# A change to a kernel

A Trainium2 kernel in Tile. Each change is traced through the code before it is run; then its result is given, and at the end why.

## The inputs

From the reference program:

~~~python
D_MODEL = 1024
BATCH = 1
SEQ = 1024
DEPTH = 1
CHUNK = 64
D_MIX = 2 * D_MODEL
SSD_WIDTH = D_MIX // 2
SSD_HEAD_DIM = 64
SSD_HEADS = SSD_WIDTH // SSD_HEAD_DIM
SSD_GROUPS = 2
SSD_HPG = SSD_HEADS // SSD_GROUPS
SSD_STATE = 128
SSD_CONV = 4
SSD_CONV_CH = SSD_WIDTH + 2 * SSD_GROUPS * SSD_STATE
SC_WIDTH = D_MIX - SSD_WIDTH
SC_GROUP_DIM = 64
SC_GROUPS = SC_WIDTH // SC_GROUP_DIM
SC_CONV = 3
IN_COLS = SSD_WIDTH + SSD_CONV_CH + SSD_HEADS + 3 * SC_WIDTH
N_EXPERT_GROUPS = 4
EXPERTS_PER_GROUP = 8
N_EXPERTS = N_EXPERT_GROUPS * EXPERTS_PER_GROUP
TOP_K_IN_GROUP = 2
D_FF_EXPERT = D_MODEL // 2
EXPERT_BLOCK = 128
EPS = 1e-6
kernel_name = "hymba_ssd_shortconv_hiermoe_layer"
_drawn_inputs = setup_inputs
def setup_inputs(seed: int = 0) -> dict:
    key = jax.random.key(seed)
    ks = jax.random.split(key, 24)
    f32 = jnp.float32
    def nrm(k, shape, scale):
        return jax.random.normal(k, shape, f32) * scale
    x = nrm(ks[0], (BATCH, SEQ, D_MODEL), 1.0)
    norm_mix = 1.0 + nrm(ks[1], (DEPTH, D_MODEL), 0.02)
    w_in = nrm(ks[2], (DEPTH, D_MODEL, IN_COLS), D_MODEL ** -0.5)
    ssd_conv_w = nrm(ks[3], (DEPTH, SSD_CONV, SSD_CONV_CH), SSD_CONV ** -0.5)
    ssd_conv_b = nrm(ks[4], (DEPTH, SSD_CONV_CH), 0.01)
    dt0 = jnp.exp(jax.random.uniform(ks[5], (DEPTH, SSD_HEADS), f32,
                                     minval=math.log(1e-3), maxval=math.log(1e-1)))
    dt_bias = dt0 + jnp.log(-jnp.expm1(-dt0))
    a_log = jnp.log(jax.random.uniform(ks[6], (DEPTH, SSD_HEADS), f32, minval=1.0, maxval=16.0))
    d_skip = 1.0 + nrm(ks[7], (DEPTH, SSD_HEADS), 0.1)
    ssd_norm = 1.0 + nrm(ks[8], (DEPTH, SSD_WIDTH), 0.02)
    sc_conv_w = nrm(ks[9], (DEPTH, SC_CONV, SC_WIDTH), SC_CONV ** -0.5)
    sc_norm = 1.0 + nrm(ks[10], (DEPTH, SC_WIDTH), 0.02)
    w_out = nrm(ks[11], (DEPTH, D_MIX, D_MODEL), D_MIX ** -0.5)
    norm_ffn = 1.0 + nrm(ks[12], (DEPTH, D_MODEL), 0.02)
    w_router_group = nrm(ks[13], (DEPTH, D_MODEL, N_EXPERT_GROUPS), D_MODEL ** -0.5)
    w_router_expert = nrm(ks[14], (DEPTH, N_EXPERT_GROUPS, D_MODEL, EXPERTS_PER_GROUP), D_MODEL ** -0.5)
    w_gate = nrm(ks[15], (DEPTH, N_EXPERTS, D_MODEL, D_FF_EXPERT), D_MODEL ** -0.5)
    w_up = nrm(ks[16], (DEPTH, N_EXPERTS, D_MODEL, D_FF_EXPERT), D_MODEL ** -0.5)
    w_down = nrm(ks[17], (DEPTH, N_EXPERTS, D_FF_EXPERT, D_MODEL), D_FF_EXPERT ** -0.5)
    final_norm = 1.0 + nrm(ks[18], (D_MODEL,), 0.02)
    return {"x": x, "norm_mix": norm_mix, "w_in": w_in, "ssd_conv_w": ssd_conv_w,
            "ssd_conv_b": ssd_conv_b, "dt_bias": dt_bias, "a_log": a_log, "d_skip": d_skip,
            "ssd_norm": ssd_norm, "sc_conv_w": sc_conv_w, "sc_norm": sc_norm, "w_out": w_out,
            "norm_ffn": norm_ffn, "w_router_group": w_router_group,
            "w_router_expert": w_router_expert, "w_gate": w_gate, "w_up": w_up,
            "w_down": w_down, "final_norm": final_norm}
def setup_inputs(seed=0):
    import zlib
    import numpy as np
    out = dict(_drawn_inputs(seed))
    spreads = {}
    factors = {'ssd_conv_b': 4.485,
     'ssd_norm': 2.924,
     'sc_norm': 2.709,
     'norm_ffn': 2.813,
     'final_norm': 2.902}
    for name, (base, spread) in spreads.items():
        noise = np.random.default_rng([zlib.crc32(name.encode()), seed]).standard_normal(out[name].shape)
        drawn = base * np.exp(spread * noise) if base else spread * noise
        out[name] = __import__('jax').numpy.asarray(drawn.astype(out[name].dtype))
    for name, factor in factors.items():
        out[name] = (out[name] * factor).astype(out[name].dtype)
    return out
~~~

## The kernel

This version passes the check below.

~~~python
from contextlib import ExitStack
import concourse.bass as bass
import concourse.tile as tile
from concourse import mybir
from concourse._compat import with_exitstack
F32 = mybir.dt.float32
FR = mybir.dt.float32r
BF = mybir.dt.bfloat16
I32 = mybir.dt.int32
AF = mybir.ActivationFunctionType
OP = mybir.AluOpType
AX = mybir.AxisListType
P = 128
T = 1024
D = 1024
TB = 512
NT = 4
KD = D // P
H = 16
HP = 64
NE = 32
NG = 4
EG = 8
FF = 512
CAP = 96
NX = T * 2 // CAP
EPS = 1e-6
BIG = 1e30
FAR = float(1 << 20)
@with_exitstack
def layer(ctx: ExitStack, tc: tile.TileContext, x, norm_mix, w_in, ssd_conv_w, ssd_conv_b, dt_bias,
          a_log, d_skip, ssd_norm, sc_conv_w, sc_norm, w_out, norm_ffn, w_router_group,
          w_router_expert, w_gate, w_up, w_down, final_norm, out):
    nc = tc.nc
    x, out = x[0], out[0]
    w_in, w_out = w_in[0], w_out[0]
    w_gate, w_up, w_down = w_gate[0], w_up[0], w_down[0]
    cst = ctx.enter_context(tc.tile_pool(name="cst", bufs=1))
    rg = ctx.enter_context(tc.tile_pool(name="rg", bufs=1))
    tk = ctx.enter_context(tc.tile_pool(name="tk", bufs=4))
    ps = ctx.enter_context(tc.tile_pool(name="ps", bufs=1, space=bass.MemoryType.PSUM))
    dr = ctx.enter_context(tc.tile_pool(name="dr", bufs=1, space=bass.MemoryType.DRAM))
    ctx.enter_context(tc.manual_schedule())
    def C(shape, name, dt=F32):
        return cst.tile(shape, dt, name=name)
    def region(tag, shape, dt=F32):
        return rg.tile(shape, dt, name=tag, tag=tag)
    def temp():
        return tk.tile([P, 512], F32, name="tk")
    def junk():
        return tk.tile([P, D], BF, name="junk", tag="tk")
    def acc_bank():
        return ps.tile([P, 512], F32, name="acc", bufs=4)
    def sd_bank():
        return ps.tile([P, 512], F32, name="sd", bufs=3)
    def sm_bank():
        return ps.tile([P, 512], F32, name="sm")
    def row_bcast(ap, n, parts=P):
        return bass.AP(tensor=ap.tensor, offset=ap.offset, ap=[[0, parts], [1, n]])
    act, dve, pe, pool, sp = nc.scalar, nc.vector, nc.tensor, nc.gpsimd, nc.sync
    def copy_a(o, i, scale=1.0):
        act.activation(o, i, AF.Copy, scale=scale)
    def stt(o, a, s, b, op0, op1):
        dve.scalar_tensor_tensor(o, a, s, b, op0=op0, op1=op1)
    def tt(o, a, b, op):
        dve.tensor_tensor(o, a, b, op=op)
    def inv_root(o, i, n):
        act.activation(o, i, AF.Sqrt, bias=eps[:o.shape[0]], scale=1.0 / n)
        dve.reciprocal(o, o)
    acT_d = dr.tile([2 * 64, P], F32, name="acT_d")
    rb_d = dr.tile([2 * 16, TB], F32, name="rb_d")
    hg_d = dr.tile([T, D], F32, name="hg_d")
    acc_d = dr.tile([T, D], F32, name="acc_d")
    X = {}
    def load_x(h, tag):
        t = region(tag, [P, NT, D])
        for i in range(NT):
            sp.dma_start(t[:, i], x[h * TB + i * P:h * TB + (i + 1) * P, :])
        return t
    X[0] = load_x(0, "SC")
    prow = temp()
    prow = prow[:, :P]
    for o, n, src in ((0, 8, norm_mix), (8, 48, ssd_conv_w), (56, 12, ssd_conv_b), (68, 8, ssd_norm),
                      (76, 24, sc_conv_w), (100, 8, sc_norm), (108, 8, norm_ffn)):
        act.dma_start(prow[o:o + n, :], bass.AP(tensor=src.tensor, offset=src.offset, ap=[[P, n], [1, P]]))
    WR = region("WR", [P, 2, 2048])
    W = [region(f"W{i}", [P, 2, 1024], FR) for i in range(4)]
    blocks, loads = [], []
    def add_blocks(kind, h, js, w, c0, r0):
        for j in js:
            if kind == "dt" or j % 2 == 0:
                loads.append((w[r0:r0 + D, c0 + j * P:c0 + j * P + (P if kind == "dt" else 2 * P)], KD))
            blocks.append((kind, h, j, len(loads) - 1, 0 if kind == "dt" else j % 2))
    for h in range(2):
        add_blocks("dt", h, [0], w_in, 2560, 0)
        add_blocks("xbc", h, range(12), w_in, 1024, 0)
        for p in range(4):
            for kind, c0 in (("c", 3600), ("v", 4624), ("b", 2576)):
                add_blocks(kind, h, (2 * p, 2 * p + 1), w_in, c0, 0)
        for j in range(8):
            if j % 2 == 0:
                loads.append((w_in[j % 4 * 256:j % 4 * 256 + 512, j // 4 * 512:j // 4 * 512 + 512], 4))
            blocks.append(("z", h, j, len(loads) - 1, j % 2))
        for j0 in (0, 4):
            add_blocks("s", h, range(j0, j0 + 4), w_out, 0, 1024)
            add_blocks("d", h, range(j0, j0 + 4), w_out, 0, 0)
    NB = len(blocks)
    HB = NB // 2
    def load_w(s):
        if s < len(loads):
            src, k = loads[s]
            n = k * src.shape[1]
            sp.dma_start(WR[:, s % 2, 0:n].rearrange("p (k c) -> p k c", k=k), src.rearrange("(k p) c -> p k c", p=P))
    def raw_w(b):
        kind, _, _, s, c = blocks[b]
        if kind == "z":
            return WR[:, s % 2, c * 1024:(c + 1) * 1024]
        if kind == "dt":
            return WR[:, s % 2, 0:1024].rearrange("p (k c) -> p k c", k=KD)[:, :, 0:H]
        return WR[:, s % 2].rearrange("p (k c) -> p k c", k=KD)[:, :, c * P:(c + 1) * P]
    def split_w(b, copy=copy_a):
        if b < NB:
            kind = blocks[b][0]
            o = [W[b % 4][:, i] for i in range(2)]
            if kind == "dt":
                v = o[0].rearrange("p (k c) -> p k c", k=KD)
                o = [v[:, :, 0:H], v[:, :, H:2 * H]]
            elif kind != "z":
                o = [t.rearrange("p (k c) -> p k c", k=KD) for t in o]
            copy(o[0], raw_w(b))
            tt(o[1], raw_w(b), o[0].bitcast(F32), OP.subtract)
    load_w(0)
    load_w(1)
    dtb = C([P, H], "dtb")
    av = C([P, H], "av")
    dsk = C([P, H], "dsk")
    act.dma_start(dtb, row_bcast(dt_bias, H))
    act.dma_start(av, row_bcast(a_log, H))
    act.dma_start(dsk, row_bcast(d_skip, H))
    jp = tk.tile([P, P], I32, name="jp", tag="tk")
    pool.iota(jp, pattern=[[1, P]], base=0, channel_multiplier=-1)
    ident = C([P, P], "ident")
    dve.tensor_scalar(ident, jp, 0.0, None, op0=OP.is_equal)
    upper = C([P, P], "upper")
    dve.tensor_scalar(upper, jp, 0.0, None, op0=OP.is_ge)
    strict = C([P, P], "strict", BF)
    dve.tensor_scalar(strict, jp, 0.0, None, op0=OP.is_gt)
    ones = C([P, P], "ones")
    pool.memset(ones, 1.0)
    sel = temp()[:, 0:P]
    pool.memset(sel, 0.0)
    pool.memset(sel[0:64, 0:P:18], 1.0)
    pool.memset(sel[64:P, 1:P:18], 1.0)
    selw = C([P, P], "selw", FR)
    dve.tensor_copy(selw, sel)
    eps = C([P, 1], "eps")
    pool.memset(eps, EPS)
    hist = C([P, 12, 3], "hist")
    schist = C([P, 8, 2], "schist")
    S = C([P, D], "S")
    dtt = C([P, 64], "dtt")
    adt = C([P, 64], "adt")
    ac = C([P, 64], "ac")
    eac = C([P, 64], "eac")
    dec = C([P, 64], "dec")
    wdt = C([P, 64], "wdt")
    ssx = C([P, 8], "ssx")
    rsx = C([P, 8], "rsx")
    ssz = C([P, 8], "ssz")
    rsz = C([P, 8], "rsz")
    ssh = C([P, NT, 8], "ssh")
    rsh = C([P, 8], "rsh")
    wr2 = C([P, KD, 72], "wr2", FR)
    g2 = C([P, D], "g2")
    lg = C([P, NT, 36], "lg")
    pc = C([P, 116], "pc")
    def PC(i):
        return pc[:, i:i + 1]
    def prep_stats(h, i):
        act.activation(junk(), X[h][:, i], AF.Square, accum_out=ssx[:, h * 4 + i:h * 4 + i + 1])
    def prep_root(h, a, b):
        s = slice(h * 4 + a, h * 4 + b)
        inv_root(rsx[:, s], ssx[:, s], D)
    def prep_scale(h, i):
        dve.tensor_scalar(X[h][:, i], X[h][:, i], rsx[:, h * 4 + i:h * 4 + i + 1], None, op0=OP.mult)
    def halves(o, k, pt, scale):
        copy_a(o[:, 0, k], pt, scale=scale)
        stt(o[:, 1, k], pt, scale, o[:, 0, k].bitcast(F32), OP.mult, OP.subtract)
    def transpose_in(src, k, o, scale):
        pt = sd_bank()
        for i in range(NT):
            pe.transpose(pt[:, i * P:(i + 1) * P], src[:, i, k * P:(k + 1) * P], ident)
        halves(o, k, pt, scale)
    XT, XB, Y, SC, SCT, SST = {}, {}, {}, {}, {}, {}
    TA_IN = ("TA", "TB")
    for i in range(NT):
        prep_stats(0, i)
        prep_root(0, i, i + 1)
        prep_scale(0, i)
        if i == 0:
            pt = sd_bank()
            pe.transpose(pt[:, 0:116], prow[0:116, :], ident[0:116, 0:116])
            dve.tensor_copy(pc, pt[:, 0:116])
    act.activation(av, av, AF.Exp)
    dve.tensor_scalar(av, av, -1.0, None, op0=OP.mult)
    XT[0] = region(TA_IN[0], [P, 2, KD, TB], FR)
    for k in range(KD):
        transpose_in(X[0], k, XT[0], PC(k))
        if k == 0:
            split_w(0)
            load_w(2)
        if k == 3:
            split_w(1)
        if k == 5:
            split_w(2)
    todo, U = {}, {}
    def at(n, f, *a):
        todo.setdefault(n, []).append((f, a))
    def mm_block(o, b, t, start, stop):
        w = W[b % 4].rearrange("p s (k c) -> p s k c", k=KD)
        for k in range(KD):
            pe.matmul(o, w[:, 0, k], t[:, 0, k], start=start and k == 0, stop=False)
            pe.matmul(o, w[:, 0, k], t[:, 1, k], start=False, stop=False)
            pe.matmul(o, w[:, 1, k], t[:, 0, k], start=False, stop=stop and k == KD - 1)
    def mm_dt(o, b, t, k):
        w = W[b % 4][:, 0].rearrange("p (k c) -> p k c", k=KD)[:, k, 0:2 * H]
        for s in range(2):
            pe.matmul(o[0:2 * H, :], w, t[:, s, k], start=k == 0 and s == 0, stop=k == KD - 1 and s == 1)
    def mm_z(o, b, t, u):
        w = W[b % 4].rearrange("p s (k c) -> p s k c", k=2)
        for i in range(NT):
            c = slice(i * P, (i + 1) * P)
            for q in range(2):
                k = 2 * u + q
                pe.matmul(o[i], t[:, 0, k, c], w[:, 0, q], start=k == 0, stop=False)
                pe.matmul(o[i], t[:, 0, k, c], w[:, 1, q], start=False, stop=False)
                pe.matmul(o[i], t[:, 1, k, c], w[:, 0, q], start=False, stop=k == KD - 1)
    def dt_post(h, j, pt):
        U["dt"] = temp()
        dve.tensor_copy(U["dt"][0:2 * H, :], pt[0:2 * H, :])
    def dt_turn(h):
        t = U.pop("dt")
        pt = sd_bank()
        for i in range(NT):
            pe.transpose(pt[:, i * 2 * H:(i + 1) * 2 * H], t[0:2 * H, i * P:(i + 1) * P], ident[0:2 * H, 0:2 * H])
        dt_soft(h, pt)
    def b64(t):
        return t[:, None, :].to_broadcast([P, NT, H])
    def v64(t):
        return t.rearrange("p (c h) -> p c h", c=NT)
    def dt_soft(h, pt):
        dts = temp()
        dt1, dt2, dt3 = (dts[:, i * 64:(i + 1) * 64] for i in range(3))
        pv = pt[:, :128].rearrange("p (c h) -> p c h", c=NT)
        tt(v64(dt1), pv[:, :, 0:H], b64(dtb), OP.add)
        tt(v64(dt1), v64(dt1), pv[:, :, H:2 * H], OP.add)
        stt(dt2, dt1, -1.0, dt1, OP.mult, OP.min)
        act.activation(dt2, dt2, AF.Exp)
        dve.tensor_scalar(dt3, dt2, 1.0, None, op0=OP.add)
        act.activation(dtt, dt3, AF.Ln)
        dve.tensor_scalar(dt3, dt3, -1.0, None, op0=OP.add)
        dve.tensor_scalar(adt, dt3, 0.0, None, op0=OP.is_equal)
        tt(dt3, dt3, adt, OP.add)
        dve.reciprocal(dt3, dt3)
        tt(dt3, dt3, dt2, OP.mult)
        tt(dtt, dtt, dt3, OP.mult)
        tt(adt, adt, dt2, OP.mult)
        tt(dtt, dtt, adt, OP.add)
        dve.tensor_scalar(dt1, dt1, 0.0, None, op0=OP.max)
        tt(dtt, dtt, dt1, OP.add)
        tt(v64(adt), v64(dtt), b64(av), OP.mult)
    CUM = {}
    def cum_mm(h):
        pt = CUM[h] = sd_bank()
        pe.matmul(pt[:, 0:64], upper, adt, start=True, stop=True)
        pe.matmul(pt[:, 64:128], ones, adt, start=True, stop=True)
        pe.matmul(pt[0:64, 128:256], adt, upper, start=True, stop=True)
    def cum_out(h):
        pt = CUM.pop(h)
        acT = temp()[0:64, 0:P]
        dve.tensor_copy(acT, pt[0:64, 128:256])
        pool.dma_start(acT_d[h * 64:(h + 1) * 64, :], acT)
        dve.tensor_copy(ac, pt[:, 0:64])
        tt(wdt, pt[:, 64:128], ac, OP.subtract)
        act.activation(eac, pt[:, 0:64], AF.Exp)
        act.activation(dec, pt[:, 64:128], AF.Exp)
        act.activation(wdt, wdt, AF.Exp)
        tt(wdt, wdt, dtt, OP.mult)
    def xbc_post(h, i, pt):
        o = XB[h][:, i]
        def w(q):
            return PC(8 + q * 12 + i)
        act.activation(o, pt, AF.Identity, bias=PC(56 + i), scale=w(3))
        for s in (1, 2, 3):
            stt(o[:, s:], pt[:, :TB - s], w(3 - s), o[:, s:], OP.mult, OP.add)
        if h == 0:
            dve.tensor_copy(hist[:, i], pt[:, TB - 3:])
        else:
            for s in (1, 2, 3):
                stt(o[:, :s], hist[:, i, 3 - s:], w(3 - s), o[:, :s], OP.mult, OP.add)
        LATE.append(o)
    LATE = []
    def xbc_silu():
        while LATE:
            o = LATE.pop()
            act.activation(o, o, AF.Silu)
    CSB = {}
    def c_post(h, j, pt):
        CSB[j] = temp()
        copy_a(CSB[j], pt)
    def v_post(h, j, pt):
        t = U["cv"][:, j % 2]
        if h == 1:
            dve.tensor_copy(t[:, 0:2], schist[:, j])
        tt(t[:, 2:], pt, CSB.pop(j), OP.mult)
        if h == 0:
            dve.tensor_copy(schist[:, j], t[:, TB:])
        copy_a(SC[h][:, j], t[:, 2:], scale=PC(92 + j))
        stt(SC[h][:, j], t[:, 1:TB + 1], PC(84 + j), SC[h][:, j], OP.mult, OP.add)
        stt(SC[h][:, j], t[:, 0:TB], PC(76 + j), SC[h][:, j], OP.mult, OP.add)
    SQ, SUM = {}, {}
    def parts(t):
        hi, lo = (tk.tile([P, 512], FR, name="part", tag="tk") for _ in range(2))
        copy_a(hi, t)
        tt(lo, t, hi.bitcast(F32), OP.subtract)
        return hi, lo
    def b_post(h, j, pt):
        tt(SC[h][:, j], SC[h][:, j], pt, OP.mult)
        act.activation(pt, SC[h][:, j], AF.Square)
        SQ[j] = parts(pt)
    def sc_sum(h, j):
        if j == 0:
            SUM[h] = sm_bank()
        for s, q in enumerate(SQ.pop(j)):
            pe.matmul(SUM[h][0:16, :], selw[:, j * 16:(j + 1) * 16], q, start=j == 0 and s == 0, stop=j == 7 and s == 1)
    RB = {}
    def sc_root(h):
        gs = temp()[0:16, :]
        inv_root(gs, SUM.pop(h)[0:16, :], 64)
        pool.dma_start(rb_d[h * 16:(h + 1) * 16, :], gs)
        RB[h] = region("P1", [P, KD, TB])
        for s in range(2):
            src = rb_d[h * 16 + s:h * 16 + s + 1, :]
            pool.dma_start(RB[h][s * 64:(s + 1) * 64],
                           bass.AP(tensor=src.tensor, offset=src.offset, ap=[[0, 64], [2 * TB, KD], [1, TB]]))
    def sc_norm_out(h, js):
        if js[0] == 0:
            SCT[h] = region(TA_IN[1 - h], [P, 2, KD, TB], FR)
        for j in js:
            o = SC[h][:, j]
            stt(o, o, PC(100 + j), RB[h][:, j], OP.mult, OP.mult)
            copy_a(SCT[h][:, 0, j], o)
        for j in js:
            tt(SCT[h][:, 1, j], SC[h][:, j], SCT[h][:, 0, j].bitcast(F32), OP.subtract)
    def ssd_seg_load(h, u):
        c, g = divmod(u, 2)
        src = acT_d[h * 64 + c * 16 + g * 8:h * 64 + c * 16 + g * 8 + 8, :]
        pool.dma_start(U["seg"][:, u % 3], row_bcast(src, 8 * P).rearrange("p (h l) -> p h l", h=8))
    def hd(t):
        return t.rearrange("p (h d) -> p h d", h=8)
    def per_head(t, c, g):
        a = t[:, c * H + g * 8:c * H + g * 8 + 8]
        return a[:, :, None].to_broadcast([P, 8, HP])
    def ssd_t(h, u):
        c, g = divmod(u, 2)
        cs = slice(c * P, (c + 1) * P)
        seg = U["seg"][:, u % 3]
        pt, pb = sd_bank(), sd_bank()
        for i in range(4):
            pe.transpose(pt[:, i * P:(i + 1) * P], XB[h][:, g * 4 + i, cs], ident)
        pe.transpose(pb[:, 0:P], XB[h][:, 8 + g, cs], ident)
        pe.matmul(pb[:, P:2 * P], XB[h][:, 8 + g, cs], XB[h][:, 10 + g, cs], start=True, stop=True)
        for r in range(8):
            k = c * H + g * 8 + r
            act.activation(seg[:, r], seg[:, r], AF.Relu, bias=ac[:, k:k + 1], scale=-1.0)
        act.activation(seg, seg, AF.Exp, scale=-1.0)
        U["t", u] = pt, pb
    def ssd_e(h, u):
        c, g = divmod(u, 2)
        pt, pb = U.pop(("t", u))
        w = U["xw"][:, u % 2]
        seg = U["seg"][:, u % 3]
        tt(U["CB"][:, u % 2], pb[:, P:2 * P], upper, OP.mult)
        copy_a(U["Bt"][:, u % 2], pb[:, 0:P])
        tt(seg, seg, U["CB"][:, u % 2][:, None, :].to_broadcast([P, 8, P]), OP.mult)
        tt(hd(w[:, 0]), hd(pt), per_head(dtt, c, g), OP.mult)
        tt(hd(w[:, 1]), hd(pt), per_head(wdt, c, g), OP.mult)
        tt(hd(w[:, 2]), hd(pt), dsk[:, g * 8:g * 8 + 8][:, :, None].to_broadcast([P, 8, HP]), OP.mult)
    def ssd_m(h, u):
        c, g = divmod(u, 2)
        w = U["xw"][:, u % 2]
        seg = U["seg"][:, u % 3]
        yd = sd_bank()
        for r in range(8):
            pe.matmul(yd[:, r * HP:(r + 1) * HP], seg[:, r], w[:, 0, r * HP:(r + 1) * HP], start=True, stop=True)
        yo = None
        if h or c:
            yo = sd_bank()
            pe.matmul(yo, XB[h][:, 10 + g, c * P:(c + 1) * P], S[:, g * 512:(g + 1) * 512], start=True, stop=True)
        st = None
        if not (h and c == NT - 1):
            st = sd_bank()
            pe.matmul(st, U["Bt"][:, u % 2], w[:, 1], start=True, stop=True)
        U["m", u] = yd, yo, st
    def ssd_post(h, u):
        c, g = divmod(u, 2)
        yd, yo, st = U.pop(("m", u))
        w = U["xw"][:, u % 2]
        gsl = slice(g * 512, (g + 1) * 512)
        y = Y[h][:, c, gsl]
        if yo is None:
            tt(y, yd, w[:, 2], OP.add)
            copy_a(S[:, gsl], st)
            return
        tt(hd(y), hd(yo), per_head(eac, c, g), OP.mult)
        tt(y, y, yd, OP.add)
        tt(y, y, w[:, 2], OP.add)
        if st is not None:
            tt(hd(S[:, gsl]), hd(S[:, gsl]), per_head(dec, c, g), OP.mult)
            tt(S[:, gsl], S[:, gsl], st, OP.add)
    def z_post(h, j, pt):
        if j % 4 == 3:
            for i in range(NT):
                zs = temp()
                act.activation(zs, pt[i], AF.Silu)
                y = Y[h][:, i, j // 4 * 512:(j // 4 + 1) * 512]
                tt(y, y, zs, OP.mult)
    def y_norm(h, g):
        s = slice(g * 4, g * 4 + 4)
        sq = junk()
        for i in range(NT):
            act.activation(sq[:, :512], Y[h][:, i, g * 512:(g + 1) * 512], AF.Square,
                           accum_out=ssz[:, g * 4 + i:g * 4 + i + 1])
        inv_root(rsz[:, s], ssz[:, s], 512)
        for i in range(NT):
            y = Y[h][:, i, g * 512:(g + 1) * 512]
            dve.tensor_scalar(y, y, rsz[:, g * 4 + i:g * 4 + i + 1], None, op0=OP.mult)
    def y_out(h, g):
        if g == 0:
            SST[h] = region(TA_IN[h], [P, 2, KD, TB], FR)
        for k in range(g * 4, g * 4 + 4):
            transpose_in(Y[h], k, SST[h], PC(68 + k))
    OUT, HT, LG, XR = {}, {}, {}, {}
    def o_room(h):
        U["ring"] = region("P2", [P, 8, 512])
    def ring(kind, j):
        o, n = ((0, 1), (1, 3), (4, 2), (6, 2))[kind]
        return U["ring"][:, o + j % n]
    def rows(t):
        return t.rearrange("p (i c) -> p i c", i=NT)
    def dram_cols(t, h, j):
        return t[h * TB:(h + 1) * TB, j * P:(j + 1) * P].rearrange("(i p) c -> p i c", p=P)
    def x_load(h, j):
        sp.dma_start(rows(ring(0, j)), dram_cols(x, h, j))
    def x_turn(h, j):
        pt = sd_bank()
        xr = ring(0, j)
        for i in range(NT):
            pe.transpose(pt[:, i * P:(i + 1) * P], xr[:, i * P:(i + 1) * P], ident)
        copy_a(ring(1, j), pt)
    def o_post(h, j, pt):
        tt(ring(1, j), ring(1, j), pt, OP.add)
        if not (h == 1 and j == KD - 1):
            HT[j] = parts(ring(1, j))
    def h_logits(h, j):
        if j == 0:
            LG[h] = sm_bank()
        if h == 1 and j == KD - 1:
            pe.matmul(LG[h][0:72, :], R["wr7"], ring(1, j), start=False, stop=True)
            return
        for s, q in enumerate(HT.pop(j)):
            pe.matmul(LG[h][0:72, :], wr2[:, j], q, start=j == 0 and s == 0, stop=h == 0 and j == KD - 1 and s == 1)
    def h_turn(h, j):
        pt = sd_bank()
        ht = ring(1, j)
        for i in range(NT):
            pe.transpose(pt[:, i * P:(i + 1) * P], ht[:, i * P:(i + 1) * P], ident)
        c = slice(j * P, (j + 1) * P)
        tt(rows(ring(2, j)), rows(pt), g2[:, None, c].to_broadcast([P, NT, P]), OP.mult)
        copy_a(ring(3, j), pt)
        sp.dma_start(dram_cols(hg_d, h, j), rows(ring(2, j)))
        sp.dma_start(dram_cols(acc_d, h, j), rows(ring(3, j)))
    def h_stats(h, j):
        sq = junk()
        for i in range(NT):
            act.activation(sq[:, :P], ring(3, j)[:, i * P:(i + 1) * P], AF.Square,
                           accum_out=ssh[:, i, j:j + 1])
    def h_root(h):
        s = slice(h * 4, h * 4 + 4)
        dve.tensor_reduce(rsh[:, s, None], ssh, axis=AX.X, op=OP.add)
        inv_root(rsh[:, s], rsh[:, s], D)
    def h_rows(h):
        U["lgT"] = temp()[0:72, :]
        copy_a(U["lgT"], LG.pop(h)[0:72, :])
    def h_cols(h):
        pt = sd_bank()
        for i in range(NT):
            pe.transpose(pt[:, i * 72:(i + 1) * 72], U["lgT"][:, i * P:(i + 1) * P], ident[0:72, 0:72])
        v = pt[:, 0:NT * 72].rearrange("p (i e) -> p i e", i=NT)
        dve.tensor_copy(lg, v[:, :, 0:36])
        tt(lg, lg, v[:, :, 36:72], OP.add)
    R = {}
    def route_load():
        R["val"] = C([P, NT, 2, 3, NE], "val")
        wr = R["wr"] = R["val"].rearrange("p i k a e -> p (i k a e)")[:, 0:KD * 36].rearrange("p (k e) -> p k e", k=KD)
        for o, n, src in ((0, NG, w_router_group[0]),) + tuple(
                (NG + EG * g, EG, w_router_expert[0, g]) for g in range(NG)):
            pool.dma_start(wr[:, :, o:o + n], src.rearrange("(k p) e -> p k e", p=P))
        pool.dma_start(g2, row_bcast(norm_ffn, D))
    def route_const():
        R["onesb"] = C([P, P], "onesb", BF)
        pool.memset(R["onesb"], 1.0)
        ii = tk.tile([P, P], I32, name="ii", tag="tk")
        pool.iota(ii, pattern=[[1, P]], base=0, channel_multiplier=0)
        R["slot"] = C([P, P], "slot")
        dve.tensor_copy(R["slot"], ii)
        R["rev"] = C([P, NE], "rev")
        dve.tensor_scalar(R["rev"], R["slot"][:, :NE], -1.0, float(NE), op0=OP.mult, op1=OP.add)
        it = C([P, 8], "it", I32)
        pool.iota(it, pattern=[[P, 8]], base=1, channel_multiplier=1)
        R["tok"] = C([P, 8], "tok")
        dve.tensor_copy(R["tok"], it)
        R["E"] = C([P, 8, 2, NE], "E", BF)
        R["M"] = C([P, 8, NE], "M", BF)
        R["M0"] = C([P, NE], "M0", BF)
        R["gate"] = C([P, 8, 2], "gate")
        R["pos"] = C([P, 8, 2], "pos")
        R["tab"] = C([CAP, 3, NE], "tab")
        R["idx"] = C([CAP, NE], "idx", I32)
        R["tmp"] = C([P, NT, NE], "tmp")
        R["lem"] = C([P, NT, NE], "lem")
        R["sm"] = C([P, NT, 8], "smalls")
        wr = R["wr"]
        for k in range(KD):
            pool.tensor_scalar(wr[:, k], wr[:, k], PC(108 + k), None, op0=OP.mult)
        R["wr7"] = C([P, 72], "wr7")
        pool.memset(R["wr7"], 0.0)
        pool.tensor_copy(R["wr7"][:, 0:36], wr[:, KD - 1])
        copy_a(wr2[:, :, 0:36], wr)
        tt(wr2[:, :, 36:72], wr, wr2[:, :, 0:36].bitcast(F32), OP.subtract)
    def one(i):
        return R["sm"][:, :, i:i + 1]
    def first(o, v, n, m):
        dve.tensor_reduce(m, v, axis=AX.X, op=OP.max)
        t = R["tmp"][:, :, :n]
        tt(t, v, m.to_broadcast([P, NT, n]), OP.is_ge)
        tt(t, t, R["rev"][:, None, :n].to_broadcast([P, NT, n]), OP.mult)
        dve.tensor_reduce(one(7), t, axis=AX.X, op=OP.max)
        tt(o, t, one(7).to_broadcast([P, NT, n]), OP.is_equal)
    def route_choose(h):
        lem = R["lem"]
        oh4 = lem[:, :, 0:NG]
        first(oh4, lg[:, :, 0:NG], NG, one(0))
        pen = R["tmp"][:, :, 0:NG]
        dve.tensor_scalar(pen, oh4, -1.0, BIG, op0=OP.add, op1=OP.mult)
        g8 = [P, NT, NG, EG]
        tt(lem.rearrange("p i (g e) -> p i g e", g=NG), lg[:, :, NG:].rearrange("p i (g e) -> p i g e", g=NG),
           pen[:, :, :, None].to_broadcast(g8), OP.add)
        E = R["E"][:, h * 4:h * 4 + 4]
        first(E[:, :, 0], lem, NE, one(2))
        stt(lem, E[:, :, 0], -1e8 * BIG, lem, OP.mult, OP.add)
        first(E[:, :, 1], lem, NE, one(3))
        tt(R["M"][:, h * 4:h * 4 + 4], E[:, :, 0], E[:, :, 1], OP.add)
    def route_gates(h):
        E = R["E"][:, h * 4:h * 4 + 4]
        ex = R["tmp"][:, :, 0:NG]
        r = rsh[:, h * 4:h * 4 + 4][:, :, None]
        tt(ex, lg[:, :, 0:NG], one(0).to_broadcast([P, NT, NG]), OP.subtract)
        tt(ex, ex, r.to_broadcast([P, NT, NG]), OP.mult)
        tt(one(4), one(3), one(2), OP.subtract)
        tt(one(4), one(4), r, OP.mult)
        act.activation(ex, ex, AF.Exp)
        act.activation(one(4), one(4), AF.Exp)
        dve.tensor_reduce(one(1), ex, axis=AX.X, op=OP.add)
        dve.tensor_scalar(one(5), one(4), 1.0, None, op0=OP.add)
        tt(one(5), one(5), one(1), OP.mult)
        g = R["gate"][:, h * 4:h * 4 + 4]
        dve.reciprocal(g[:, :, 0:1], one(5))
        tt(g[:, :, 1:2], g[:, :, 0:1], one(4), OP.mult)
        for k in range(2):
            v = R["val"][:, :, k]
            tt(v[:, :, 1], E[:, :, k], g[:, :, k:k + 1].to_broadcast([P, NT, NE]), OP.mult)
            tt(v[:, :, 2], E[:, :, k], r.to_broadcast([P, NT, NE]), OP.mult)
    def route_pos_mm(h):
        M = R["M"]
        pt = R["pp"] = sd_bank()
        for i in range(NT):
            o = pt[:, i * NE:(i + 1) * NE]
            if h:
                pe.matmul(o, R["onesb"], R["M0"], start=True, stop=False)
            for q in range(i):
                pe.matmul(o, R["onesb"], M[:, h * 4 + q], start=(not h) and q == 0, stop=False)
            pe.matmul(o, strict, M[:, h * 4 + i], start=(not h) and i == 0, stop=True)
        if not h:
            tt(R["M0"], M[:, 0], M[:, 1], OP.add)
            tt(R["M0"], R["M0"], M[:, 2], OP.add)
            tt(R["M0"], R["M0"], M[:, 3], OP.add)
    def route_pos(h):
        E = R["E"][:, h * 4:h * 4 + 4]
        tok = R["tok"][:, h * 4:h * 4 + 4]
        for k in range(2):
            tt(R["val"][:, :, k, 0], E[:, :, k], tok[:, :, None].to_broadcast([P, NT, NE]), OP.mult)
        pt = R.pop("pp")[:, 0:NT * NE].rearrange("p (i e) -> p i e", i=NT)
        for k in range(2):
            tt(R["tmp"], E[:, :, k], pt, OP.mult)
            dve.tensor_reduce(R["pos"][:, h * 4:h * 4 + 4, k:k + 1], R["tmp"], axis=AX.X, op=OP.add)
    def route_hot(h):
        R["oh"] = []
        for k in range(2):
            o = temp().rearrange("p (i s) -> p i s", i=NT)
            R["oh"].append(o)
            for i in range(NT):
                dve.tensor_scalar(o[:, i, :CAP], R["slot"][:, :CAP], R["pos"][:, h * 4 + i, k:k + 1], None,
                                  op0=OP.is_equal)
    def route_tab(h, a, b):
        pt = R["tp"] = sd_bank()
        n = 0
        for k in range(2):
            for i in range(NT):
                pe.matmul(pt[:CAP, 0:(b - a) * NE], R["oh"][k][:, i, :CAP], R["val"][:, i, k, a:b].rearrange("p a e -> p (a e)"),
                          start=n == 0, stop=n == 7)
                n += 1
    def route_tab_out(h, a, b):
        pt = R.pop("tp")[:CAP, 0:(b - a) * NE].rearrange("p (a e) -> p a e", a=b - a)
        tab = R["tab"][:, a:b]
        if h == 0:
            dve.tensor_copy(tab, pt)
        else:
            tt(tab, tab, pt, OP.add)
    def route_index():
        t = R["tmp"][:CAP, 0]
        dve.tensor_scalar(t, R["tab"][:, 0], 0.0, FAR, op0=OP.is_equal, op1=OP.mult)
        stt(R["idx"], R["tab"][:, 0], -1.0, t, OP.add, OP.add)
    order = [("g", 0), ("u", 0)]
    for e in range(NE):
        if e + 1 < NE - 1:
            order += [("g", e + 1), ("u", e + 1)]
        order += [("d", e)]
        if e == NE - 2:
            order += [("g", e + 1), ("u", e + 1)]
    HALVES = [("SC", 0), ("SC", 1), ("P1", 0), ("P1", 1), ("Y", 0), ("Y", 1), ("TA", 0), ("TA", 1), ("TA", 2),
              ("TA", 3), ("WR", 0), ("WR", 1), ("P2", 0), ("P2", 1), ("N", 0)]
    NR = len(HALVES)
    raw = {}
    def raw_half(q):
        tag, i = HALVES[q % NR]
        if tag not in raw:
            raw[tag] = region(tag, [P, {"TA": 8192, "N": 2048}.get(tag, 4096)])
        return raw[tag][:, i * 2048:(i + 1) * 2048]
    def load_m(q):
        if q < 2 * len(order):
            kind, e = order[q // 2]
            k = 4 if kind == "d" else 8
            src = {"g": w_gate, "u": w_up, "d": w_down}[kind][e]
            c = q % 2 * 2048
            sp.dma_start(raw_half(q), src.rearrange("(p k) f -> p (k f)", k=k)[:, c:c + 2048])
    def split_hi(c):
        copy_a(TAB[:, c % 4, 0], raw_half(c // 2)[:, c % 2 * 1024:(c % 2 + 1) * 1024])
    def split_lo(c):
        tt(TAB[:, c % 4, 1], raw_half(c // 2)[:, c % 2 * 1024:(c % 2 + 1) * 1024], TAB[:, c % 4, 0].bitcast(F32),
           OP.subtract)
    def split_m(c):
        if c < 4 * len(order):
            split_hi(c)
            split_lo(c)
            if c % 2:
                load_m(c // 2 + NR)
    for h in range(2):
        b0 = h * HB + 1
        at(b0 + 1, dt_turn, h)
        at(b0 + 3, cum_mm, h)
        at(b0 + 4, cum_out, h)
        for u in range(8):
            at(b0 + 11 + 3 * u, ssd_seg_load, h, u)
            at(b0 + 13 + 3 * u, ssd_t, h, u)
            at(b0 + 14 + 3 * u, ssd_e, h, u)
            at(b0 + 15 + 3 * u, ssd_m, h, u)
            at(b0 + 16 + 3 * u, ssd_post, h, u)
        at(b0 + 37, sc_root, h)
        for j in range(0, 8, 2):
            at(b0 + 40 + j // 4, sc_norm_out, h, (j, j + 1))
        for g in range(2):
            at(b0 + 41 + 4 * g, y_norm, h, g)
            at(b0 + (44, 47)[g], y_out, h, g)
        at(b0 + 43, o_room, h)
        for j in range(8):
            nd = b0 + 48 + j + (4 if j > 3 else 0)
            at(nd - 2, x_load, h, j)
            at(nd - 1, x_turn, h, j)
        if h == 1:
            for q, n in enumerate((44, 44, 45, 46, 47, 49, 55, 56, 57, 57, 58, 58)):
                at(b0 + n, load_m, q)
            at(b0 + 47, load_m, 14)
        if h == 0:
            at(b0 + 46, lambda: X.__setitem__(1, load_x(1, "SC")))
            for i in range(NT):
                at(b0 + 50 + i // 2, prep_stats, 1, i)
            at(b0 + 52, prep_root, 1, 0, 4)
            for i in range(NT):
                at(b0 + 53, prep_scale, 1, i)
            at(b0 + 56, lambda: XT.__setitem__(1, region(TA_IN[1], [P, 2, KD, TB], FR)))
            for k in range(KD):
                at(b0 + 56 + k // 2, lambda k=k: transpose_in(X[1], k, XT[1], PC(k)))
            at(b0 + 28, route_load)
            at(b0 + 38, route_const)
            e0 = b0 + HB + 2
            at(e0 + 1, h_root, 0)
            at(e0 + 2, h_rows, 0)
            at(e0 + 3, h_cols, 0)
            at(e0 + 4, route_choose, 0)
            at(e0 + 6, route_pos_mm, 0)
            at(e0 + 7, route_pos, 0)
            at(e0 + 7, route_gates, 0)
            at(e0 + 8, route_hot, 0)
            at(e0 + 10, route_tab, 0, 0, 3)
            at(e0 + 10, route_tab_out, 0, 0, 3)
    post = {"dt": dt_post, "xbc": xbc_post, "c": c_post, "v": v_post, "b": b_post, "z": z_post, "d": o_post}
    for n in range(NB):
        kind, h, j = blocks[n][:3]
        if n % HB == 0:
            XB[h] = region(TA_IN[1 - h], [P, 12, TB])
        if n % HB == 12:
            p1 = region("P1", [P, 28, P])
            U["seg"] = p1[:, 0:24].rearrange("p (u h) l -> p u h l", u=3)
            U["Bt"], U["CB"] = p1[:, 24:26], p1[:, 26:28]
            p2 = region("P2", [P, 2 * (TB + 2) + 6 * 512])
            U["cv"] = p2[:, 0:2 * (TB + 2)].rearrange("p (j t) -> p j t", j=2)
            U["xw"] = p2[:, 2 * (TB + 2):].rearrange("p (u a c) -> p u a c", u=2, a=3)
            if h == 0:
                pool.memset(U["cv"][:, :, 0:2], 0.0)
            SC[h] = region("SC", [P, KD, TB])
            Y[h] = region("Y", [P, NT, D])
        xbc_silu()
        if n:
            kp, hp, jp_, pp = last
            if kp in post:
                post[kp](hp, jp_, pp)
        if kind in ("s", "d"):
            if kind == "s":
                OUT[j] = acc_bank()
            pt = OUT[j] if kind == "s" else OUT.pop(j)
            mm_block(pt, n, SCT[h] if kind == "s" else SST[h], kind == "s", kind == "d")
        elif kind == "z":
            pt = [acc_bank() for i in range(NT)] if j % 4 == 0 else last[3]
            mm_z(pt, n, XT[h], j % 4)
        elif kind == "dt":
            pt = acc_bank()
            for k in range(KD):
                mm_dt(pt, n, XT[h], k)
        else:
            pt = acc_bank()
            mm_block(pt, n, XT[h], True, True)
        if n + 3 < NB and blocks[n + 3][4] == 0:
            load_w(blocks[n + 3][3] + 1)
        split_w(n + 3)
        for f, a in todo.pop(n, []):
            f(*a)
        last = kind, h, j, pt
        if kind == "b":
            at(n + 1 + (j < 7), sc_sum, h, j)
        if kind == "d":
            if n + 1 < NB:
                at(n + 1, h_logits, h, j)
                at(n + 1, h_turn, h, j)
            if n + 2 < NB:
                at(n + 2, h_stats, h, j)
    o_post(*last[1:])
    h_logits(1, KD - 1)
    h_rows(1)
    h_turn(1, KD - 1)
    h_cols(1)
    route_choose(1)
    TAB = region("TB", [P, 4, 2, 1024], FR)
    split_hi(0)
    route_pos_mm(1)
    h_stats(1, KD - 2)
    h_stats(1, KD - 1)
    route_pos(1)
    route_hot(1)
    route_tab(1, 0, 1)
    route_tab_out(1, 0, 1)
    route_index()
    load_m(12)
    load_m(13)
    split_hi(1)
    def more_count():
        pt = sd_bank()
        for i in range(8):
            pe.matmul(pt[:, 0:NE], R["onesb"], R["M"][:, i], start=i == 0, stop=i == 7)
        return pt
    def more_blocks(pt):
        nb, sa, sb = R["tmp"][:, 0], R["tmp"][:, 1], R["tmp"][:, 2]
        dve.tensor_scalar(nb, pt[:, 0:NE], float(CAP), None, op0=OP.is_gt)
        for i in range(2, (T - 1) // CAP + 1):
            stt(nb, pt[:, 0:NE], float(CAP * i), nb, OP.is_gt, OP.add)
        src, dst = nb, sa
        for d in (1, 2, 4, 8, 16):
            dve.tensor_copy(dst[:, :d], src[:, :d])
            tt(dst[:, d:], src[:, d:], src[:, :NE - d], OP.add)
            src, dst = dst, (sb if dst is sa else sa)
        R["nb"], R["cum"] = nb, src
    def more_list():
        R["nx"] = C([1, 1], "nx", I32)
        dve.tensor_copy(R["nx"], R["cum"][0:1, NE - 1:NE])
        R["xe"], R["xr"] = C([P, NX], "xe"), C([P, NX], "xr")
        t = R["val"].rearrange("p i k a e -> p (i k a) e")[:, :NX]
        tt(t, R["cum"][:, None, :].to_broadcast([P, NX, NE]), R["slot"][:, 0:NX][:, :, None].to_broadcast([P, NX, NE]),
           OP.is_le)
        dve.tensor_reduce(R["xe"][:, :, None], t, axis=AX.X, op=OP.add)
        tt(t, t, R["nb"][:, None, :].to_broadcast([P, NX, NE]), OP.mult)
        dve.tensor_reduce(R["xr"][:, :, None], t, axis=AX.X, op=OP.add)
        tt(R["xr"], R["slot"][:, 0:NX], R["xr"], OP.subtract)
        dve.tensor_scalar(R["xr"], R["xr"], 1.0, float(CAP), op0=OP.add, op1=OP.mult)
        dve.tensor_scalar(R["xe"], R["xe"], float(NE - 1), None, op0=OP.min)
    def more_block(b):
        f = region("P1", [P, 4096])
        e_f, r_f = f[:, 0:1], f[:, 1:2]
        dve.tensor_copy(e_f, R["xe"][:, bass.ds(b, 1)])
        dve.tensor_copy(r_f, R["xr"][:, bass.ds(b, 1)])
        e_i = tk.tile([P, 512], I32, name="tk", tag="tk")
        dve.tensor_copy(e_i[0:1, 0:1], e_f[0:1])
        ev = sp.value_load(e_i[0:1, 0:1], min_val=0, max_val=NE - 1)
        w = {}
        for kind, src, tag, k in (("g", w_gate, "SC", 8), ("u", w_up, "WR", 8), ("d", w_down, "Y", 4)):
            w[kind] = region(tag, [P, 4096])
            sp.dma_start(w[kind], src[bass.ds(ev, 1)].rearrange("e (p k) f -> p (e k f)", k=k))
        sel, oh = f[:, 32:64], f[:, 128:128 + CAP]
        dve.tensor_scalar(sel, R["slot"][:, 0:NE], e_f, None, op0=OP.is_equal)
        pt = sd_bank()
        n = 0
        for i in range(8):
            for k in range(2):
                t, m = f[:, 256:256 + NE], f[:, 64:65]
                tt(t, R["E"][:, i, k], sel, OP.mult)
                dve.tensor_reduce(m, t, axis=AX.X, op=OP.add)
                v = f[:, 66:69]
                tt(v[:, 0:1], m, R["tok"][:, i:i + 1], OP.mult)
                tt(v[:, 1:2], m, R["gate"][:, i, k:k + 1], OP.mult)
                tt(v[:, 2:3], m, rsh[:, i:i + 1], OP.mult)
                q = f[:, 69:70]
                tt(q, R["pos"][:, i, k:k + 1], r_f, OP.subtract)
                dve.tensor_scalar(oh, R["slot"][:, :CAP], q, None, op0=OP.is_equal)
                pe.matmul(pt[:CAP, 0:3], oh, v, start=n == 0, stop=n == 15)
                n += 1
        tab, far = f[:CAP, 70:73], f[:CAP, 73:74]
        dve.tensor_copy(tab, pt[:CAP, 0:3])
        dve.tensor_scalar(far, tab[:, 0:1], 0.0, FAR, op0=OP.is_equal, op1=OP.mult)
        idx = tk.tile([P, 512], I32, name="tk", tag="tk")[:CAP, 0:1]
        stt(idx, tab[:, 0:1], -1.0, far, OP.add, OP.add)
        z = region("W0", [P, 2, D])
        pool.memset(z[:CAP, 0], 0.0)
        pool.indirect_dma_start(out=z[:CAP, 0], out_offset=None, in_=hg_d,
                                in_offset=bass.IndirectOffsetOnAxis(ap=idx, axis=0),
                                bounds_check=T - 1, oob_is_err=False)
        xt = region("W1", [P, KD, CAP])
        for s in range(2):
            pt = sd_bank()
            for k in range(4):
                pe.transpose(pt[:, k * CAP:(k + 1) * CAP], z[:CAP, 0].rearrange("t (q k) -> t k q", k=KD)[:, s * 4 + k],
                             ident[:CAP, :CAP])
            copy_a(xt[:, s * 4:s * 4 + 4], pt[:, 0:4 * CAP].rearrange("p (k t) -> p k t", k=4))
        pg, pu = acc_bank(), acc_bank()
        for pt, kind in ((pg, "g"), (pu, "u")):
            for k in range(KD):
                pe.matmul(pt[:CAP], xt[:, k], w[kind][:, k * 512:(k + 1) * 512], start=k == 0, stop=k == KD - 1)
        sg, hid = f[:CAP, 512:1024], f[:CAP, 1024:1536]
        act.activation(sg, pg[:CAP], AF.Silu, scale=tab[:, 2:3])
        stt(hid.rearrange("p (k q) -> p q k", q=P), pu[:CAP].rearrange("p (q k) -> p q k", k=4), tab[:, 2:3],
            sg.rearrange("p (q k) -> p q k", k=4), OP.mult, OP.mult)
        pt = sd_bank()
        for k in range(4):
            pe.transpose(pt[:, k * CAP:(k + 1) * CAP], hid[:, k * P:(k + 1) * P], ident[:CAP, :CAP])
        ht = f[:, 1536:1536 + 4 * CAP].rearrange("p (k t) -> p k t", k=4)
        copy_a(ht, pt[:, 0:4 * CAP].rearrange("p (k t) -> p k t", k=4))
        for n in range(2):
            pt = acc_bank()
            for k in range(4):
                c = k * 1024 + n * 512
                pe.matmul(pt[:CAP], ht[:, k], w["d"][:, c:c + 512], start=k == 0, stop=k == 3)
            act.activation(z[:CAP, 1, n * 512:(n + 1) * 512], pt[:CAP], AF.Copy, scale=tab[:, 1:2])
        pool.indirect_dma_start(out=acc_d, out_offset=bass.IndirectOffsetOnAxis(ap=idx, axis=0),
                                in_=z[:CAP, 1], in_offset=None, bounds_check=T - 1, oob_is_err=False,
                                compute_op=OP.add)
    GX = region("W3", [CAP, 2, D])
    XTE = [region(f"W{i}", [P, 2, KD, CAP], FR) for i in range(2)]
    HTE = region("W2", [P, 2, 2, 4, CAP], FR)
    YE = [S[:CAP], g2[:CAP]]
    pool.memset(GX, 0.0)
    def gather(e):
        if e < NE:
            pool.indirect_dma_start(
                out=GX[:, e % 2], out_offset=None, in_=hg_d,
                in_offset=bass.IndirectOffsetOnAxis(ap=R["idx"][:, e:e + 1], axis=0),
                bounds_check=T - 1, oob_is_err=False)
    def turned(o, pt):
        v = pt[:, 0:4 * CAP].rearrange("p (k t) -> p k t", k=4)
        copy_a(o[:, 0], v)
        tt(o[:, 1], v, o[:, 0].bitcast(F32), OP.subtract)
    def tok_trans(e):
        if e < NE:
            g = GX[:, e % 2].rearrange("t (q k) -> t k q", k=KD)
            for s in range(2):
                pt = acc_bank()
                for k in range(4):
                    pe.transpose(pt[:, k * CAP:(k + 1) * CAP], g[:, s * 4 + k], ident[:CAP, :CAP])
                turned(XTE[e % 2][:, :, s * 4:s * 4 + 4], pt)
    PS, SG, HID = {}, {}, {}
    def mm_gu(c, kind, e):
        r = c % 4
        if r == 0:
            PS[kind, e] = acc_bank()[:CAP]
        pt = PS[kind, e]
        w = TAB[:, c % 4].rearrange("p s (k f) -> p s k f", k=2)
        a = XTE[e % 2]
        for q in range(2):
            k = 2 * r + q
            pe.matmul(pt, a[:, 0, k], w[:, 0, q], start=k == 0, stop=False)
            pe.matmul(pt, a[:, 0, k], w[:, 1, q], start=False, stop=False)
            pe.matmul(pt, a[:, 1, k], w[:, 0, q], start=False, stop=k == KD - 1)
    def mm_d(c, e):
        k = c % 4
        if k == 0:
            PS["d", e] = [sd_bank()[:CAP], sd_bank()[:CAP]]
        w = TAB[:, c % 4].rearrange("p s (n f) -> p s n f", n=2)
        a = HTE[:, e % 2]
        for n, pt in enumerate(PS["d", e]):
            pe.matmul(pt, a[:, 0, k], w[:, 0, n], start=k == 0, stop=False)
            pe.matmul(pt, a[:, 0, k], w[:, 1, n], start=False, stop=False)
            pe.matmul(pt, a[:, 1, k], w[:, 0, n], start=False, stop=k == 3)
    def silu_gate(e):
        SG[e] = temp()[:CAP]
        act.activation(SG[e], PS.pop(("g", e)), AF.Silu, scale=R["tab"][:, 2, e:e + 1])
    def hidden(e):
        HID[e] = temp()[:CAP]
        stt(HID[e].rearrange("p (k q) -> p q k", q=P), PS.pop(("u", e)).rearrange("p (q k) -> p q k", k=4),
            R["tab"][:, 2, e:e + 1], SG.pop(e).rearrange("p (q k) -> p q k", k=4), OP.mult, OP.mult)
    def hid_trans(e):
        hid = HID.pop(e)
        pt = sm_bank()
        for k in range(4):
            pe.transpose(pt[:, k * CAP:(k + 1) * CAP], hid[:, k * P:(k + 1) * P], ident[:CAP, :CAP])
        turned(HTE[:, e % 2], pt)
    def down_out(e):
        y = YE[e % 2]
        for n, pt in enumerate(PS.pop(("d", e))):
            act.activation(y[:, n * 512:(n + 1) * 512], pt, AF.Copy, scale=R["tab"][:, 1, e:e + 1])
        pool.indirect_dma_start(
            out=acc_d, out_offset=bass.IndirectOffsetOnAxis(ap=R["idx"][:, e:e + 1], axis=0),
            in_=y, in_offset=None, bounds_check=T - 1, oob_is_err=False, compute_op=OP.add)
    gather(0)
    gather(1)
    split_lo(0)
    split_lo(1)
    load_m(NR)
    split_m(2)
    tok_trans(0)
    h_root(1)
    route_gates(1)
    split_m(3)
    gather(2)
    between = {}
    for e in range(NE):
        g, u, d = (4 * order.index((kind, e)) for kind in "gud")
        between.setdefault(g + 4, []).append((silu_gate, e))
        between.setdefault(u + 4, []).append((hidden, e))
        between.setdefault(u + {0: 6, NE - 2: 6, NE - 1: 4}.get(e, 10), []).append((hid_trans, e))
        if e:
            between.setdefault(3 if e == 1 else u - 6, []).append((tok_trans, e))
            between.setdefault(3 if e == 1 else u - 6, []).append((gather, e + 2))
        if e < NE - 1:
            between.setdefault(d + 4, []).append((down_out, e))
    for c in range(4 * len(order)):
        kind, e = order[c // 4]
        if kind == "d":
            mm_d(c, e)
        else:
            mm_gu(c, kind, e)
        if c == 1:
            route_tab(1, 1, 3)
            route_tab_out(1, 1, 3)
        for f, x in between.pop(c + 1, []):
            f(x)
        split_m(c + 4)
        if c == 34:
            cnt = more_count()
        elif c == 38:
            more_blocks(cnt)
        elif c == 46:
            more_list()
    for f, x in between.pop(4 * len(order), []):
        f(x)
    assert not between, between
    down_out(NE - 1)
    with tc.For_i(0, nc.values_load(R["nx"], min_val=0, max_val=NX), 1) as b:
        more_block(b)
    fin = [region(t, [P, 4, D]) for t in ("Y", "SC")]
    fo = [region(t, [P, 4, D]) for t in ("P1", "WR")]
    fg = region("W3", [P, D])
    act.dma_start(fg, row_bcast(final_norm, D))
    for i in range(8):
        sp.dma_start(fin[i // 4][:, i % 4], acc_d[i * P:(i + 1) * P, :])
    for i in range(8):
        t, o = fin[i // 4][:, i % 4], fo[i // 4][:, i % 4]
        act.activation(junk(), t, AF.Square, accum_out=ssx[:, i:i + 1])
        inv_root(rsx[:, i:i + 1], ssx[:, i:i + 1], D)
        stt(o, t, rsx[:, i:i + 1], fg, OP.mult, OP.mult)
        sp.dma_start(out[i * P:(i + 1) * P, :], o)
_INS = ["x", "norm_mix", "w_in", "ssd_conv_w", "ssd_conv_b", "dt_bias", "a_log", "d_skip", "ssd_norm",
        "sc_conv_w", "sc_norm", "w_out", "norm_ffn", "w_router_group", "w_router_expert", "w_gate",
        "w_up", "w_down", "final_norm"]
_OUTS = [((1, T, D), "float32")]
def kernel(**inputs):
    import numpy as np
    import concourse.bacc as bacc
    from concourse.bass_utils import run_bass_kernel_spmd
    nc = bacc.Bacc("TRN2", target_bir_lowering=False, num_devices=1, dynamic_dma_scratch_size=8192)
    arrays, args = {}, []
    for name in _INS:
        a = np.ascontiguousarray(inputs[name])
        arrays[f"in_{name}_dram"] = a
        args.append(nc.dram_tensor(f"in_{name}_dram", a.shape, mybir.dt.from_np(a.dtype), kind="ExternalInput").ap())
    for i, (shape, dtype) in enumerate(_OUTS):
        dt = mybir.dt.from_np(np.dtype(dtype))
        args.append(nc.dram_tensor(f"out_{i}_dram", shape, dt, kind="ExternalOutput").ap())
    with tile.TileContext(nc) as tc:
        layer(tc, *args)
    r = run_bass_kernel_spmd(nc, [arrays], core_ids=[0])
    return r.results[0]["out_0_dram"]
~~~

## The check

Each version is built for the chip and then run in the instruction-level simulator with its race detector on. The run must end, and the outputs must be finite and agree with the reference within bounds. A version can fail by a data race, a semaphore race, a deadlock, NaN or inf, wrong values, a read of memory that it has not written, or a refusal by the build. The simulator fills memory that was never written with NaN and refuses most reads of bytes that still belong to an earlier tile. Tile gives a tile its slot at its first write; tiles of one tag take their slots in the order in which the code first writes them, while other ready work may be reordered; a deadlock over slots is found when the kernel is built. The race detector takes semaphore waits and drains, with what follows from them, as order. Queue order serves between TensorE's matmuls and transposes, except in the row-tile case below; on another engine it does not order a compute instruction's write after an earlier compute instruction's read, whatever the distance. It also counts as data races, when nothing orders them, two engines on one PSUM bank and 32-partition quadrant, reads included; two matmuls from different row tiles of one tiling mode into one bank and quadrant; and two Pool instructions in which different Q7 cores both read or both write the same 16 partitions, the cores being counted from each operand's start partition. A wait on an engine's compute instruction covers its earlier compute instructions. Most reads of SBUF or PSUM bytes last written under another tensor's name are refused, padding included.

## Change 1, to the kernel above

~~~diff
--- before.py
+++ after.py
@@ -968,7 +968,7 @@
             between.setdefault(3 if e == 1 else u - 6, []).append((tok_trans, e))
             between.setdefault(3 if e == 1 else u - 6, []).append((gather, e + 2))
         if e < NE - 1:
-            between.setdefault(d + 4, []).append((down_out, e))
+            between.setdefault(d + (9 if e < NE - 2 else 4), []).append((down_out, e))
     for c in range(4 * len(order)):
         kind, e = order[c // 4]
         if kind == "d":
~~~

### Trace

1. One hunk, one line. The key under which `(down_out, e)` is filed in `between` goes from `d + 4` to `d + 9` for e < NE - 2 (0 to 29), and stays `d + 4` for e = 30. Touched by timing: the two `sd` PSUM banks of `PS["d", e]` (`bufs=3`), `YE[e % 2]` (`S`, `g2`), the scatter into `acc_d`, and the ACT queue position of the two Copy activations. No shape, index or byte count alters.

2. Positions in `order`. It starts g0 u0 g1 u1 d0 g2 u2 d1, so d_e is entry 4 + 3e for e up to 29: d0 at c = 16, d1 at 28, d2 at 40, d28 at 352, d29 at 364. For e = 29 the loop appends g30, u30, d29. For e = 30 the test `e + 1 < NE - 1` is 31 < 31, false, so d30 comes directly: entry 92, c = 368 to 371. Then g31 is at c = 372, u31 at 376, d31 at 380. The assert on `between` holds, since every key is at most 384 and is popped.

3. First trips. `mm_d(16, 0)` takes two `sd` banks. `for f, x in between.pop(c + 1, [])` now runs `down_out(0)` after c = 24; d1 starts at c = 28. Are three banks enough? Two are held, and the next pair is first written four steps after the release, so yes.

4. `more_count` at c = 34 takes an `sd` bank. `down_out(1)` now comes after c = 36, so d1's two banks plus the count bank make exactly three. `more_blocks(cnt)` reads the count bank at c = 38, and d2 first writes at c = 40. This closes, with all three released by then. `route_tab(1, 1, 3)` at c = 1 precedes d0 and closes too.

5. Does `YE` or `acc_d` suffer? For e = 0 to 28, `down_out(e)` is still 12 steps after `down_out(e - 1)`, and Tile tracks the write of `y` against the older scatter. The summands of `acc_d` are the same. At the end `down_out(30)` (key 372) now precedes `down_out(29)` (key 373); they use different `YE` tiles, and addition in the other order is harmless.

6. Last trips. `mm_d(364, 29)` makes two `sd` tiles. `down_out(29)` is filed at 373, so it is written after c = 372. Between them, at c = 368, `PS["d", e] = [sd_bank()[:CAP], sd_bank()[:CAP]]` for e = 30 makes two more. That is four live tiles for `bufs=3`. The n = 0 matmul of d30 gets the third slot; the n = 1 matmul with `start=k == 0` needs a slot of d29.

7. Can ACT release it in time? Release of a d29 bank needs `act.activation(y[...], pt, AF.Copy...)` of `down_out(29)`. In code order that sits behind `split_m(372)`, run at c = 368. Its `split_hi` writes `TAB[:, 0, 0]`, since 372 % 4 = 0, while `mm_d(368)` reads `TAB[:, 0]`, also 368 % 4 = 0. So the split waits for all matmuls of c = 368, among them the one without a bank. The Trainium skill's PSUM page says that ScalarE's queue is strict FIFO, so the later Copy cannot pass the split once they are queued as written.

8. The chain closes on itself: PE at c = 368, n = 1 waits for `down_out(29)`; ACT reaches that only after `split_hi(372)`; that waits for PE at c = 368. Might the Copy be reordered ahead? `ctx.enter_context(tc.manual_schedule())` points to the written order, though its own lines are not printed. In the old schedule `down_out(29)` was keyed 368, run after c = 367, before d30's first write, so no such overlap existed.

9. Weighing: e = 0 to 28 closes with three banks. For e = 29, d30 follows d29 directly, and the fourth `sd` tile is demanded before the release is written. The forecast is a slot deadlock found at build; the only escape is a reordering of ACT work.

Verdict before the run: it deadlocks (chance of passing: 5 in 100).

### Result

The version deadlocked.

~~~text
DeadlockException: Deadlock detected!
Tile sd_10049 (needed by I-10053, InstMatmult from kernel.py::927) is waiting for a slot of tag 'sd' (without tag= or offset=, a tile's tag is its name) of pool 'ps' (bufs=3); all of that tag's slots are held by sd_10007, sd_10008, sd_10048.
If the tiles on a line above must be live at the same time, raise bufs= for their tag or give some of them another tag.
  line 1025, in kernel: with tile.TileContext(nc) as tc:
~~~

## Trying a fix

Steps 6 to 8 found this fault: sd_10007 and sd_10008 are the pair of d29, sd_10048 and sd_10049 that of d30, and I-10053 is the n = 1 matmul. The repair excludes e = 29 from the delay, because only there do consecutive down blocks lack the eight gate and up steps between them.

~~~diff
--- before.py
+++ after.py
@@ -969,5 +969,5 @@
             between.setdefault(3 if e == 1 else u - 6, []).append((gather, e + 2))
         if e < NE - 1:
-            between.setdefault(d + (9 if e < NE - 2 else 4), []).append((down_out, e))
+            between.setdefault(d + (9 if e < NE - 3 else 4), []).append((down_out, e))
     for c in range(4 * len(order)):
         kind, e = order[c // 4]
~~~

Expert 29 returns to key 368, after c = 367 and before d30 takes its pair at c = 368. Expert 28, the last delayed one, gets key 361, three steps before d29 at c = 364. At c = 34 the count bank beside d1's pair makes three, the limit. What remains is the later scatter beside the gathers and the reuse of `YE`, which Tile orders, so passing is likely. Chance of passing: 91 in 100.

The patched version passed the check.

The pass confirms that keeping `down_out(29)` at key 368 closes the fault, and that the later keys for e = 0 to 28 hold with three `sd` slots. The patched version was not run on a chip. The patch cures the fault and gives up only expert 29's delay.

## Why change 1 failed

The deciding rule is in the check's text and the deadlock message: a tile takes its slot at its first write, and a tag has no more slots than `bufs`. When all the slots are held, the last access of one of the older tiles must therefore be able to run without waiting, directly or through other work, for the tile that needs the slot. Before the change, the key `d + 4` ran every `down_out(e)` of e = 0 to 30 ahead of the next down block, whatever the spacing.

On a chip. The build stops while the instructions are being ordered, so no program exists and nothing reaches a chip.

The trace in hindsight. The forecast was right, and steps 6 to 8 decided it. Step 5 has a wrong range, "for e = 0 to 28, `down_out(e)` is still 12 steps after `down_out(e - 1)`": e = 0 has no predecessor, and e = 29 belongs too (373 - 361 = 12), so it is 1 to 29. Step 5 also saw `down_out(30)` written before `down_out(29)`, but the trace never used it as a second link closing the cycle: its Copy reads the bank that d30 cannot get. Step 8 leaned on unprinted lines of `manual_schedule`, and step 9 left reordering of scalar-engine work open; the result settles that it did not save the build. In the patched version `down_out(29)` is again written before `down_out(30)`.

To carry over. When a release of pool slots is moved later in an unrolled schedule, recount the live tiles at each first write of the tag, above all where the spacing between groups is irregular, here at the last trips, and check what stands ahead of the release on its engine.
